# A change to a kernel

A Trainium2 kernel in raw Bass. Each change is traced through the code before it is run; then its result is given, and at the end why.

## The inputs

From the reference program:

~~~python
D_MODEL = 2048
BATCH = 1
SEQ = 256
DEPTH = 2
S5_WIDTH = D_MODEL // 2
S5_GROUP = 16
S5_GROUPS = S5_WIDTH // S5_GROUP
S5_STATE = 64
DA_HEADS = 8
DA_HEAD_DIM = 64
DA_V_DIM = 2 * DA_HEAD_DIM
DA_WIDTH = DA_HEADS * DA_V_DIM
E_IN = 2 * S5_WIDTH + 4 * DA_WIDTH
E_OUT = S5_WIDTH + DA_WIDTH
FOX_HEADS = 16
FOX_HEAD_DIM = D_MODEL // FOX_HEADS
FOX_WIDTH = FOX_HEADS * FOX_HEAD_DIM
O_IN = 4 * FOX_WIDTH + FOX_HEADS
Q_BLOCK = 128
N_EVEN = (DEPTH + 1) // 2
N_ODD = DEPTH // 2
EPS = 1e-6
kernel_name = "hybrid_s5_diffattn_fox_block"
~~~

The reference program's inputs, by name, type and shape:

~~~text
x: float32 [1, 256, 2048]
e_norm: float32 [1, 2048]
e_w_in: float32 [1, 2048, 6144]
e_w_out: float32 [1, 2048, 2048]
s5_lambda_re: float32 [1, 64, 64]
s5_lambda_im: float32 [1, 64, 64]
s5_log_dt: float32 [1, 64]
s5_b_re: float32 [1, 64, 64, 16]
s5_b_im: float32 [1, 64, 64, 16]
s5_c_re: float32 [1, 64, 16, 64]
s5_c_im: float32 [1, 64, 16, 64]
s5_d: float32 [1, 1024]
s5_w_glu: float32 [1, 1024, 1024]
s5_b_glu: float32 [1, 1024]
da_q_norm: float32 [1, 128]
da_k_norm: float32 [1, 128]
da_lambda_q1: float32 [1, 64]
da_lambda_k1: float32 [1, 64]
da_lambda_q2: float32 [1, 64]
da_lambda_k2: float32 [1, 64]
da_out_norm: float32 [1, 128]
o_norm: float32 [1, 2048]
o_w_in: float32 [1, 2048, 8208]
o_b_f: float32 [1, 16]
o_w_out: float32 [1, 2048, 2048]
fox_q_norm: float32 [1, 128]
fox_k_norm: float32 [1, 128]
~~~

## The kernel

This version passes the check below. Parts that the changes do not touch are left out, as marked.

~~~python
from contextlib import ExitStack
import math
import numpy as np
import concourse.bass as bass
from concourse import mybir
F32 = mybir.dt.float32
F32R = mybir.dt.float32r
I32 = mybir.dt.int32
ALU = mybir.AluOpType
ACT = mybir.ActivationFunctionType
AX = mybir.AxisListType
P = 128
T = 256
NT = T // P
D = 2048
KT = D // P
CW = 512
# ... lines 18 to 25 left out
NCH = T // HOP
TB = 8
TH = TB // 2
DA_PAIRS = 4
FOX_GROUPS = 4
FOX_HEADS = 4
# ... lines 32 to 70 left out
FOX_QKT = {20: 0, 22: 1, 24: 2, 26: 3}
# ... lines 72 to 81 left out
class Count:
    def __init__(self, sem):
        self.sem, self.base, self.local, self.it, self.per = sem, 0, 0, None, 0
    def enter(self, it, per):
        self.it, self.per, self.local = it, per, 0
    def leave(self, trips):
        assert self.local == self.per, (self.local, self.per)
        self.base += self.per * trips
        self.it, self.local = None, 0
    def inc(self, ins):
        ins.then_inc(self.sem, 1)
# ... lines 93 to 99 left out
def build(nc, d, out_dram):
    ctx = ExitStack()
    with ctx:
        def sb(name, shape, dt=F32):
            return ctx.enter_context(nc.sbuf_tensor(name, shape, dt))
        def sem(name):
            return ctx.enter_context(nc.semaphore(name))
        raw = sb("raw", [P, RING, UK * CW])
        wh = sb("wh", [P, RING, UK * CW], F32R)
        wl = sb("wl", [P, RING, UK * CW], F32R)
        xh = sb("xh", [P, KT, T], F32R)
        xl = sb("xl", [P, KT, T], F32R)
        with nc.sbuf_tensor("early", [P, 4, CT * T], F32) as early:
            pass
        yh = sb("yh", [P, KT, T], F32R)
        yl = sb("yl", [P, KT, T], F32R)
        res = sb("res", [P, NT, D])
        uz = sb("uz", [P, KT, T])
        scr = sb("scr", [P, SCR])
        con = sb("con", [P, CON])
        used = {"scr": 0, "con": 0}
        def carve(name, *shape, parts=P):
            buf = scr if name == "scr" else con
            n = int(np.prod(shape))
            at = used[name]
            used[name] += n
            assert used[name] <= (SCR if name == "scr" else CON), (name, used[name])
            v = buf[0:parts, at:at + n]
            if len(shape) == 2:
                v = v.rearrange("p (a b) -> p a b", a=shape[0])
            if len(shape) == 3:
                v = v.rearrange("p (a b c) -> p a b c", a=shape[0], b=shape[1])
            return v
        ident = carve("con", P)
        ones = carve("con", P)
        upto = carve("con", P)
        dist = carve("con", 3 * P)
        mask = carve("con", 3 * P)
# ... lines 138 to 164 left out
        cq = small_at(117, 4)
# ... lines 166 to 174 left out
        vz = carve("scr", NT, CW)
        qkt = carve("scr", 2, 2, T)
        s_sb = carve("scr", 4, 3 * P)
        p_t = carve("scr", 2, 3 * P)
        y_o = qkt.rearrange("p h b (t e) -> p h (b t) e", t=NT)[:, :, 0:NT, :]
        main0 = used["scr"]
        xin = carve("scr", TB, 2, P)
        prod = [carve("scr", 2, TH * NCH) for _ in range(2)]
        rot = [carve("scr", 2, TH * NCH) for _ in range(2)]
        hst = [carve("scr", 2, TH * NCH) for _ in range(2)]
        ba = carve("scr", 2, TB, HOP * 32)
        diag_d = carve("scr", 2, P)
# ... lines 187 to 202 stand in the diff
        rows_e = carve("scr", P, parts=16)
        rows = carve("scr", P, parts=37)
        lamr_r = carve("scr", P, parts=GP)
        lami_r = carve("scr", P, parts=GP)
        ldt_r = carve("scr", 2, 64, parts=GP)
# ... lines 208 to 213 left out
        assert used["scr"] <= main0
        used["scr"] = main0
        flat = carve("scr", main1 - main0)
        tab_t = [x.rearrange("p r n -> p (r n)").rearrange("p (i c) -> p i c", i=TB) for x in prod]
        bt = [flat[:, 4096 + 512 * k:4608 + 512 * k].rearrange("p (a h) -> p a h", a=GP) for k in range(2)]
        ca_t = [flat[:, 3072 + 640 * k:3072 + 640 * (k + 1)].rearrange("p (i k h) -> p i k h", i=TB, k=5)
                for k in range(2)]
        ba_t = [x.rearrange("p r n -> p (r n)").rearrange("p (i s h) -> p i s h", i=TB, s=HOP) for x in prod]
        phc = carve("scr", 4, GP + 2)
# ... lines 223 to 230 stand in the diff
        q_f, k_f, v_f, z_f = (fox[:, c] for c in range(4))
        keep = res.rearrange("p t n -> p (t n)")
        ca = keep[:, 0:2560].rearrange("p (r i k h) -> p r i (k h)", r=2, i=TB, k=5)
        near = keep[:, 2560:3584].rearrange("p (i n) -> p i n", i=TB)
# ... lines 235 to 237 left out
        bank = [ctx.enter_context(nc.psum_tensor(f"bank{i}", [P, CW], F32)) for i in range(8)]
        acc = [bank[0:2], bank[2:4]]
        trb, scb, xb, yb = bank[4], bank[5], bank[6], bank[7]
        out0_acc = [[xb, yb], acc[1], acc[0], acc[1]]
        raw_in = [sem(f"raw_in{i}") for i in range(RING)]
        raw_half, hi_half, lo_half, first_half = (sem(n) for n in ("raw_half", "hi_half", "lo_half", "first_half"))
        hi_done = sem("hi_done")
        lo_done = sem("lo_done")
        unit_used = sem("unit_used")
        acc_free = [sem("acc_free0"), sem("acc_free1")]
        x_in = [sem(f"x_in{k}") for k in range(UNITS)]
        rows_in, par_in, bc_in, s5_in, wf_in, res_in = (sem(n) for n in
            ("rows_in", "par_in", "bc_in", "s5_in", "wf_in", "res_in"))
        out_done = sem("out_done")
        pool_const, tile_ps, tile_hi, tile_lo = (sem(n) for n in
            ("pool_const", "tile_ps", "tile_hi", "tile_lo"))
        ssq_done, r_done, diag_done, rbc_ps, rbc_done = (sem(n) for n in
            ("ssq_done", "r_done", "diag_done", "rbc_ps", "rbc_done"))
        prm_rows, prm_ps, prm_ld, prm_exp, prm_ang, prm_trig = (sem(n) for n in
            ("prm_rows", "prm_ps", "prm_ld", "prm_exp", "prm_ang", "prm_trig"))
        c_ps_in, bc_b, bc_c, pw_done, zeros = (sem(n) for n in
            ("c_ps_in", "bc_b", "bc_c", "pw_done", "zeros"))
        tab_ang, tab_abs, tab_done = (sem(n) for n in ("tab_ang", "tab_abs", "tab_done"))
        u4_done, slopes = sem("u4_done"), sem("slopes")
        ba_done, ca_done, dd_done, steps_done = (sem(n) for n in
            ("ba_done", "ca_done", "dd_done", "steps_done"))
        t_ps, xin_sb, near_ps, near_sb, x_ps, x_read, h_done, y_ps = (sem(n) for n in
            ("t_ps", "xin_sb", "near_ps", "near_sb", "x_ps", "x_read", "h_done", "y_ps"))
        gelu_done, s5_hi, s5_lo, v_out = sem("gelu_done"), sem("s5_hi"), sem("s5_lo"), sem("v_out")
        qk_sq, qk_ss, qk_rn, qk_ready = sem("qk_sq"), sem("qk_ss"), sem("qk_rn"), sem("qk_ready")
        qkt_ps, qkt_sb, sc_ps, sc_max, p_exp, p_ready, pt_ps, pt_sb = (sem(n) for n in
# ... lines 269 to 275 stand in the diff
        x1_done, x1_kept, x1_ps, x1_hi, x1_lo, x1_ssq, r2_done, r2_sum = (sem(n) for n in
            ("x1_done", "x1_kept", "x1_ps", "x1_hi", "x1_lo", "x1_ssq", "r2_done", "r2_sum"))
        f_sbuf, f_tps = sem("f_sbuf"), sem("f_tps")
        wf_hi, wf_lo, f_ps, f_z, f_abs, f_exp1, f_ln, f_ls, c_ps, c_done = (sem(n) for n in
            ("wf_hi", "wf_lo", "f_ps", "f_z", "f_abs", "f_exp1", "f_ln", "f_ls", "c_ps", "c_done"))
        dve_link, act_link, pool_link = (Count(sem(n)) for n in ("dve_link", "act_link", "pool_link"))
        lambda_done = sem("lambda_done")
# ... lines 283 to 286 left out
        def fox_no(i, h):
            return FOX_HEADS * i + (2 * DA_PAIRS + h)
        def fox_score(i, h):
            return FOX_HEADS * i + (4 * DA_PAIRS + h)
        def s5_at(n, s, i):
            return s + 2 * UNITS * (n - 1 - i)
        def place(eng, at):
            return at if isinstance(at, int) else eng.snap(at)
# ... lines 295 to 298 left out
        def _(sp):
            def load(c, j, src):
                dst = raw[:, j % RING, :]
                if isinstance(c, int) and (c, j) == (0, 0):
# ... lines 303 to 310 left out
            def chunk(c, cols, rot_kt=0):
                for j in range(UNITS):
                    src = cols(j)
                    if isinstance(c, int):
# ... lines 315 to 318 left out
            def s5_cols(j):
                if c == 0:
                    q = slice(j * UK * P, (j + 1) * UK * P)
# ... lines 322 to 325 left out
            def pair_cols(w, base, width, j, at):
                v = unit_rows(w, UK * j)[:, :, base:base + 2 * width]
                return v.rearrange("p k (b s) -> p k b s", b=2)[:, :, :, bass.ds(at, 2 * HD)]
# ... lines 329 to 342 left out
            with sp.Fori(1, FOX_GROUPS) as i:
                for c in range(4):
                    at = sp.snap(i * CW + D * c)
                    for j in range(UNITS):
                        need = sp.snap(i * FOX_UNITS + (UNITS * (CH_FOX + c) + j - RING + 1))
                        sp.wait_ge(lo_done, need)
                        load(None, j, unit_rows(w_o, UK * j)[:, :, bass.ds(at, CW)])
# ... lines 350 to 355 left out
        def _(pe):
            def unit_ready(c, j):
                pe.wait_ge(lo_done, (c * UNITS) + (j + 1))
            def rows_unit(c, j, left, kts, pair, out=None):
                lh, ll = left
                unit_ready(c, j)
                end = isinstance(c, int) and (c, j) == (CH_END - 1, UNITS - 1)
# ... lines 363 to 365 left out
                for a, t in order:
# ... lines 367 to 373 left out
                    mm = nc.tensor.matmul(o, l_lo, w_hi, start=False, stop=last)
                    if end and (a, t) == (UK - 1, 0):
                        mm.then_inc(first_half, 1)
                mm.then_inc(unit_used, 1)
            def cols_unit(c, j, right, kt_of, banks, nk, width, late=False):
# ... lines 379 to 381 left out
                for a in range(nk):
# ... lines 383 to 389 left out
                    for n in range(width // P):
# ... lines 391 to 397 left out
                        mm = nc.tensor.matmul(o, w_lo, rh[:, kt, :], start=False, stop=last, skip_group_check=True)
                        if late and last and n == 3:
                            mm.then_inc(glu_half, 1)
                mm.then_inc(unit_used, 1)
            def chunk_start(pair, free):
                pe.wait_ge(acc_free[pair], free + 1)
            def qk_turn(a, h):
# ... lines 405 to 415 left out
                for b in range(2):
                    for t in range(NT):
                        at = b * T + h * HD
                        mm = nc.tensor.transpose(o[:, b * T + t * P:b * T + (t + 1) * P],
                                                 qk[:, t, at:at + HD], ident)
                mm.then_inc(qkt_ps, 1)
            def scores(a, h, comp):
# ... lines 423 to 430 left out
                for o, t, w in ((0, 1, T), (T, 0, P)):
                    mm = nc.tensor.matmul(scb[:, o:o + w], s_sb[:, 2 * h + comp, t * P:(t + 1) * P],
                                          qkt[:, h, 1, 0:w], start=True, stop=True)
                mm.then_inc(sc_ps, 1)
            def p_turn(a, h):
# ... lines 436 to 441 left out
                for b in range(3):
                    mm = nc.tensor.transpose(trb[:, b * P:(b + 1) * P],
                                             s_sb[:, 2 * h, b * P:(b + 1) * P], ident)
                mm.then_inc(pt_ps, 1)
            def values(a, h):
# ... lines 447 to 453 left out
                v = [vz[:, t, h * HD:(h + 1) * HD] for t in range(NT)]
                nc.tensor.matmul(scb[:, 0:P], p_t[:, h, 2 * P:3 * P], v[0], start=True, stop=True)
                nc.tensor.matmul(scb[:, P:2 * P], p_t[:, h, 0:P], v[0], start=True, stop=False)
                nc.tensor.matmul(scb[:, P:2 * P], p_t[:, h, P:2 * P], v[1], start=False, stop=True)\
                    .then_inc(pv_ps, 1)
            def y_turn(a, h):
# ... lines 460 to 463 left out
                o = (trb, scb)[h]
                for t in range(NT):
                    mm = nc.tensor.transpose(o[:, t * P:(t + 1) * P], y_o[:, h, t, :], ident)
                mm.then_inc(yt_ps, 1)
# ... lines 468 to 481 left out
            def fox_qk_turn(i, h):
# ... lines 483 to 488 left out
                for b, x in enumerate((q_f, k_f)):
                    for t in range(NT):
                        mm = nc.tensor.transpose(trb[:, b * T + t * P:b * T + (t + 1) * P],
                                                 x[:, t, h * HD:(h + 1) * HD], ident)
                mm.then_inc(qkt_ps, 1)
# ... lines 494 to 505 stand in the diff
                if h == 0:
                    pe.wait_ge(qkt_sb, fox_no(i, FOX_HEADS))
                else:
                    pe.wait_ge(pt_sb, fox_no(i, h))
                for b in range(3):
                    mm = nc.tensor.transpose(trb[:, b * P:(b + 1) * P], s_sb[:, h, b * P:(b + 1) * P], ident)
                mm.then_inc(pt_ps, 1)
# ... lines 513 to 522 left out
            def fox_y_turn(i, h):
                pe.wait_ge(y_ready, fox_no(i, h) + 2)
                pe.wait_ge(yt_lo, fox_no(i, h) + 1)
                for t in range(NT):
                    mm = nc.tensor.transpose(xb[:, t * P:(t + 1) * P], y_o[:, h % 2, t, :], ident)
                mm.then_inc(yt_ps, 1)
            def fox_early(i, s):
                if s in FOX_QKT:
                    fox_qk_turn(i, FOX_QKT[s])
# ... lines 532 to 542 left out
            def s5_turn(i, k):
# ... lines 544 to 555 left out
                for e in range(2):
                    for r in range(2):
                        at = (2 * e + r) * P
                        mm = nc.tensor.transpose(o[:, at:at + P], ba[:, r, 2 * k + e, :], ident)
                mm.then_inc(t_ps, 1)
            def s5_near(i, h):
# ... lines 562 to 566 left out
                for e in range(TH):
# ... lines 568 to 570 left out
                    mm = nc.tensor.matmul(o[0:32, at:at + 32], ident[:, 32 * e:32 * e + 32],
                                          diag_d[:, h, 32 * e:32 * e + 32], start=False, stop=True)
                mm.then_inc(near_ps, 1)
            def s5_in_x(i, h):
# ... lines 575 to 579 left out
                for e in range(TH):
                    t = TH * h + e
                    for r in range(2):
                        at = r * (TH * NCH) + e * NCH
                        mm = nc.tensor.matmul(o[:, at:at + NCH], xin[:, t, r, :], u4[:, TB * i + t, :], start=True, stop=True)
                mm.then_inc(x_ps, 1)
# ... lines 586 to 591 left out
            def s5_out_y(i, h):
                pe.wait_ge(h_done, 2 * i + (h + 1))
                for e in range(TH):
                    t = TH * h + e
                    for r in range(2):
                        mm = nc.tensor.matmul(xb[:, t * NCH + 1:(t + 1) * NCH], ca[:, r, t, 32:32 + P],
                                              hst[h][:, r, e * NCH:(e + 1) * NCH - 1], start=False, stop=r == 1,
                                              skip_group_check=True)
                if h:
                    mm.then_inc(y_ps, 1)
# ... lines 602 to 620 left out
            nc.tensor.transpose(xb[:, 0:16], rows_e, ident[0:16, 0:16]).then_inc(prm_ps, 1)
            def tiles(b):
# ... lines 623 to 625 left out
                for e in range(2):
                    for t in range(NT):
                        kt = 2 * b + e
                        mm = nc.tensor.transpose(bank[4 + b % 2][:, e * T + t * P:e * T + (t + 1) * P],
                                                 res[:, t, kt * P:(kt + 1) * P], ident)
                mm.then_inc(tile_ps, 1)
# ... lines 632 to 640 left out
            def c_turn(k):
# ... lines 642 to 645 left out
                for e in range(CT // 2):
                    a = CT // 2 * (k % 2) + e
                    mm = nc.tensor.transpose(bank[4 + k][:, e * P:(e + 1) * P],
                                             c_n[:, k // 2, a, :, :].rearrange("p g n -> p (g n)"), ident)
                mm.then_inc(c_ps_in, 1)
# ... lines 651 to 657 left out
            for c in range(2):
                chunk_start(c, 0)
                for j in range(UNITS):
# ... lines 661 to 665 left out
                    if c == 1 and j == 1:
                        pe.wait_ge(diag_done, 1)
                        nc.tensor.matmul(yb[:, 0:T], ones, rbc, start=True, stop=True).then_inc(rbc_ps, 1)
# ... lines 669 to 695 left out
            def x1_turn(n):
# ... lines 697 to 699 left out
                for b in range(2):
# ... lines 701 to 703 left out
                    for e in range(2):
                        for t in range(NT):
                            at = (2 * b + e) * P
                            mm = nc.tensor.transpose(o[:, e * T + t * P:e * T + (t + 1) * P],
                                                     x1_st[n % 2][:, t, at:at + P], ident)
                    mm.then_inc(x1_ps, 1)
# ... lines 710 to 723 left out
            def fox_gates():
                pe.wait_ge(wf_lo, 1)
                for kt in range(KT):
                    for x, first, last in ((xh, kt == 0, False), (xl, False, kt == KT - 1)):
                        mm = nc.tensor.matmul(yb[0:32, 0:T], wf2[:, kt, :], x[:, kt, :], start=first, stop=last)
                mm.then_inc(f_ps, 1)
            def fox_turn():
                pe.wait_ge(f_sbuf, 1)
                for t in range(NT):
                    mm = nc.tensor.transpose(yb[:, 400 + 32 * t:432 + 32 * t], f_sb[:, t * P:(t + 1) * P], ident[0:32, 0:32])
                mm.then_inc(f_tps, 1)
# ... lines 735 to 775 left out
            for n in range(4):
# ... lines 777 to 780 left out
                for j in range(UNITS):
                    if n == 0 and j == 0:
                        pe.wait_ge(yt_lo, fox_no(FOX_GROUPS - 1, 0) + 1)
                    if n == 0 and j >= UNITS - 2:
                        pe.wait_ge(yt_lo, fox_no(FOX_GROUPS - 1, 2 * (j - UNITS + 3)) + 1)
# ... lines 786 to 788 left out
        def split_hi(act, c, j):
# ... lines 790 to 792 left out
            act.wait_ge(unit_used, c * UNITS + (j - RING + 2)) if not (isinstance(c, int) and c * UNITS + j < RING) else None
            nc.scalar.activation(wh[:, j % RING, :], raw[:, j % RING, :], ACT.Copy).then_inc(hi_done, 1)
        def split_lo(dve, c, j):
# ... lines 796 to 798 left out
            nc.vector.tensor_tensor(wl[:, j % RING, :], raw[:, j % RING, :],
                                    wh[:, j % RING, :].bitcast(F32), ALU.subtract).then_inc(lo_done, 1)
        @block.scalar
        def _(act):
# ... lines 803 to 975 left out
            def qkt_out(a, h):
# ... lines 977 to 980 left out
                nc.scalar.activation(qkt[:, h, 1, :], o[:, T:2 * T], ACT.Copy, scale=g_qk[0][:, 1:2]).then_inc(qkt_sb, 1)
# ... lines 982 to 1058 left out
            def fox_cols(i, h):
                act.wait_ge(sc_max, fox_score(i, h) - 1)
                if isinstance(i, int) and i == 0 and h == 0:
                    act.wait_ge(c_done, 2)
                nc.scalar.activation(cq[:, 2 * (h % 2):2 * (h % 2) + 2].rearrange("p (a b) -> p a b", b=1),
                                     c_sb[:, :, bass.ds(place(act, FOX_HEADS * i + h), 1)], ACT.Copy).then_inc(fox_cq, 1)
            def fox_qkt_out(i, h):
                act.wait_ge(qkt_ps, fox_no(i, h) + 1)
                act.wait_ge(sc_ps, fox_score(i, h) - 1)
                if h == 0:
                    act.wait_ge(yt_ps, fox_no(i, 0))
                for b in range(2):
                    ins = nc.scalar.activation(qkt[:, h % 2, b, :], trb[:, b * T:(b + 1) * T], ACT.Copy,
                                               scale=g_qk[1][:, b:b + 1])
                ins.then_inc(qkt_sb, 1)
            def fox_exps(i, h):
                act.wait_ge(sc_max, fox_score(i, h) + 1)
                for t, o, w in ((0, T, P), (1, 0, T)):
                    ins = nc.scalar.activation(s_sb[:, h, o:o + w], s_sb[:, h, o:o + w], ACT.Exp,
# ... lines 1078 to 1084 left out
            def fox_yt_out(i, h):
                act.wait_ge(yt_ps, fox_no(i, h) + 1)
                kt = place(act, FOX_HEADS * i + h)
                nc.scalar.activation(yh[:, bass.ds(kt, 1), :], xb[:, 0:T].rearrange("p (a t) -> p a t", a=1), ACT.Copy)\
                    .then_inc(yt_hi, 1)
            def fox_early(i, s):
# ... lines 1091 to 1097 left out
                if s in FOX_QKT:
                    fox_qkt_out(i, FOX_QKT[s])
                    fox_cols(i, FOX_QKT[s])
# ... lines 1101 to 1157 left out
            def side(s):
                if s == 0:
                    x1_up(3)
                if s == 2:
                    act.wait_ge(wf_in, 16)
                    nc.scalar.activation(wf2[:, :, 0:16], wf, ACT.Copy).then_inc(wf_hi, 1)
# ... lines 1164 to 1166 left out
                if s == 10:
                    act.wait_ge(f_z, 1)
                    nc.scalar.activation(lsa, ls, ACT.Abs).then_inc(f_abs, 1)
                    act.wait_ge(f_abs, 1)
                    nc.scalar.activation(lsa, lsa, ACT.Exp, scale=-1.0).then_inc(f_abs, 1)
                if s == 11:
                    act.wait_ge(f_exp1, 1)
                    nc.scalar.activation(lsa, lsa, ACT.Ln).then_inc(f_ln, 1)
                if s == 13:
# ... lines 1176 to 1181 stand in the diff
                side(s)
            with act.Fori(1, FOX_GROUPS) as i:
                for s in range(FOX_UNITS):
                    split_hi(act, 4 * i + (CH_FOX + s // UNITS), s % UNITS + LEAD)
                    fox_late(i - 1, s, LATE_PT, LATE_YT)
                    fox_early(i, s)
            for n in range(4):
                for j in range(UNITS):
                    if UNITS * (CH_OUT1 + n) + j + LEAD < UNITS * CH_END:
                        split_hi(act, CH_OUT1 + n, j + LEAD)
                    if n == 0:
                        fox_late(FOX_GROUPS - 1, j, OUT1_PT, OUT1_YT)
# ... lines 1194 to 1200 left out
        def _(dve):
            def link(ins):
                dve_link.inc(ins)
                dve.wait_ge(dve_link.sem, dve_link.value())
# ... lines 1205 to 1211 left out
            def tiles_low(b):
                dve.wait_ge(tile_hi, 2 * b + 2)
                for e in range(2):
                    kt = 2 * b + e
                    v.scalar_tensor_tensor(out=xl[:, kt, :], in0=bank[4 + b % 2][:, e * T:(e + 1) * T],
                                           scalar=e_col[:, kt:kt + 1], in1=xh[:, kt, :].bitcast(F32),
                                           op0=ALU.mult, op1=ALU.subtract).then_inc(tile_lo, 1)
            tiles_low(0)
            for half, done, then in ((0, hi_half, lo_half), (1, hi_done, lo_done)):
                at = slice(half * CW, (half + 1) * CW)
                dve.wait_ge(done, 1)
                v.tensor_tensor(wl[:, 0, at], raw[:, 0, at], wh[:, 0, at].bitcast(F32), ALU.subtract).then_inc(then, 1)
# ... lines 1224 to 1226 left out
            def diagonal():
                dve.wait_ge(r_done, 1)
                dve.wait_ge(pool_const, 1)
                for t in range(NT):
                    ins = v.tensor_scalar(rbc[:, t * P:(t + 1) * P], ident, r_tok[:, t:t + 1], None, ALU.mult)
# ... lines 1232 to 1241 left out
            def turns():
# ... lines 1243 to 1247 left out
                link(v.tensor_scalar(n, th, 1.0 / TWO_PI, MAGIC, ALU.mult, ALU.add))
                link(v.tensor_scalar(n, n, -MAGIC, None, ALU.add))
                link(v.scalar_tensor_tensor(out=a, in0=n, scalar=-PI_A, in1=th, op0=ALU.mult, op1=ALU.add))
                link(v.scalar_tensor_tensor(out=a, in0=n, scalar=-PI_B, in1=a, op0=ALU.mult, op1=ALU.add))
                link(v.tensor_scalar(phr[:, :], a, 1.0 / TWO_PI, None, ALU.mult))
                link(v.tensor_copy(ph_hi, phr[:, :].bitcast(F32)))
                link(v.scalar_tensor_tensor(out=b, in0=ph_hi, scalar=-PI_A, in1=a, op0=ALU.mult, op1=ALU.add))
                link(v.scalar_tensor_tensor(out=b, in0=ph_hi, scalar=-PI_B, in1=b, op0=ALU.mult, op1=ALU.add))
                link(v.tensor_tensor(n, n, ph_hi, ALU.add))
                link(v.scalar_tensor_tensor(out=b, in0=n, scalar=-PI_C, in1=b, op0=ALU.mult, op1=ALU.add))
                link(v.tensor_scalar(ph_lo, b, 1.0 / TWO_PI, None, ALU.mult))
                link(v.tensor_tensor(turn, ph_hi, ph_lo, ALU.add))
                v.tensor_copy(ph_all, turn).then_inc(prm_ang, 1)
            def b_factors():
                link(v.tensor_tensor(t1, lr, lr, ALU.mult))
                link(v.tensor_tensor(t2, li, li, ALU.mult))
                link(v.tensor_tensor(den, t1, t2, ALU.add))
# ... lines 1265 to 1271 left out
                v.tensor_scalar(nr, pr[:, 1, :], -1.0, None, ALU.add)
# ... lines 1273 to 1275 left out
                link(v.tensor_tensor(kr, t1, t2, ALU.add))
# ... lines 1277 to 1279 left out
                link(v.tensor_tensor(ki, t1, t2, ALU.subtract))
                link(v.tensor_tensor(ki, ki, den, ALU.mult))
            def powers():
# ... lines 1283 to 1285 left out
                for k in (1, 2):
# ... lines 1287 to 1290 left out
                    link(v.tensor_tensor(pr[:, 2 * k, :], t1, t2, ALU.subtract))
# ... lines 1292 to 1307 left out
            def gains():
# ... lines 1309 to 1318 left out
                v.tensor_reduce(lt[:, 0:2], lamv[:, 0:4:2, :], AX.X, ALU.add).then_inc(lambda_done, 1)
# ... lines 1320 to 1412 left out
            def rotate_out(i, h):
# ... lines 1414 to 1422 left out
                v.tensor_tensor(hst[h][:, 1, :], a1[:, 1, :], a2[:, 0, :], ALU.add).then_inc(h_done, 1)
                dve.wait_ge(h_done, 2 * i + (h + 1))
            def s5_low(i):
                dve.wait_ge(s5_hi, i + 1)
                at = slice(2 * i, 2 * i + 2)
                v.tensor_tensor(yl[:, at, :], uz[:, at, :], yh[:, at, :].bitcast(F32), ALU.subtract).then_inc(s5_lo, 1)
# ... lines 1429 to 1449 left out
            def log_steps():
                dve.wait_ge(par_in, 16 * 12)
                v.tensor_copy(ldt_r, ldt_in.rearrange("p (a b) -> p a b", b=1).to_broadcast([GP, 2, 64])).then_inc(prm_rows, 1)
            def cols_out(c, at):
                dve.wait_ge(unit_used, UNITS * (c + 1) + 1)
                for half in range(2):
                    o = acc[c % 2][half][:, :].rearrange("p (a t) -> p a t", a=2)
                    ins = v.tensor_tensor(uz[:, at + 2 * half:at + 2 * half + 2, :], o,
                                          rbc.rearrange("p (a t) -> p a t", a=1).to_broadcast([P, 2, T]), ALU.mult)
# ... lines 1459 to 1473 left out
            def qk_squares(i, t):
                n = CW // 64
                dve.wait_ge(qk_sq, i * NT + (t + 1))
                link(v.tensor_reduce(ssn[:, t * n:(t + 1) * n].rearrange("p (a s) -> p a s", a=2),
                                     s_sb[:, 1:4:2, 0:T].rearrange("p a (s e) -> p a s e", e=64), AX.X, ALU.add))
                at = ssn[:, t * n:(t + 1) * n]
                v.tensor_scalar(at, at, 1.0 / 64, EPS, ALU.mult, ALU.add).then_inc(qk_ss, 1)
            def qk_norm(i, t):
# ... lines 1482 to 1485 left out
                v.tensor_tensor(x, x, rn.to_broadcast([P, n, 64]), ALU.mult).then_inc(qk_ready, 1)
            def score_in(a, k):
                dve.wait_ge(sc_ps, score_no(a, k) + 1)
                link(v.scalar_tensor_tensor(out=s_sb[:, k, :], in0=dist, scalar=slope[:, k // 2:k // 2 + 1],
                                            in1=scb[:, 0:3 * P], op0=ALU.mult, op1=ALU.add))
                v.tensor_reduce(nmax[:, 2 * k:2 * k + 1], s_sb[:, k, T:T + P], AX.X, ALU.max, negate=True)
                v.tensor_reduce(nmax[:, 2 * k + 1:2 * k + 2], s_sb[:, k, 0:T], AX.X, ALU.max, negate=True).then_inc(sc_max, 1)
            def combine(a, h):
# ... lines 1494 to 1497 left out
                for t, o, w in ((0, T, P), (1, 0, T)):
                    p1, p2 = s_sb[:, 2 * h, o:o + w], s_sb[:, 2 * h + 1, o:o + w]
                    ins = v.tensor_scalar(p2, p2, rec[:, k + 2 + t:k + 3 + t], None, ALU.mult)
                link(ins)
                for t, o, w in ((0, T, P), (1, 0, T)):
                    p1, p2 = s_sb[:, 2 * h, o:o + w], s_sb[:, 2 * h + 1, o:o + w]
                    ins = v.scalar_tensor_tensor(out=p1, in0=p1, scalar=rec[:, k + t:k + t + 1], in1=p2,
                                                 op0=ALU.mult, op1=ALU.subtract)
                ins.then_inc(p_ready, 1)
            def head_out(a, h):
# ... lines 1508 to 1511 left out
                for t in range(NT):
                    ins = v.scalar_tensor_tensor(out=y_o[:, h, t, :], in0=scb[:, t * P:(t + 1) * P],
                                                 scalar=scale[:, t:t + 1], in1=vz[:, t, T + h * HD:T + (h + 1) * HD],
                                                 op0=ALU.mult, op1=ALU.mult)
                ins.then_inc(y_ready, 1)
            def yt_low(a, h):
                n = head_no(a, h)
                dve.wait_ge(yt_hi, n + 1)
                kt = bass.ds(2 * a + (h + 8), 1)
                v.scalar_tensor_tensor(out=yl[:, kt, :], in0=(trb, scb)[h][:, 0:T].rearrange("p (a t) -> p a t", a=1),
                                       scalar=g_dao, in1=yh[:, kt, :].bitcast(F32),
                                       op0=ALU.mult, op1=ALU.subtract).then_inc(yt_lo, 1)
# ... lines 1524 to 1550 left out
                            if NORM_SLOT[t] == s:
                                qk_norm(i, t)
                        split_lo(dve, 2 * i + (CH_DA + c), j + LEAD)
            def fox_squares(i, b, t):
                m = 4 * (2 * b + t)
# ... lines 1556 to 1577 stand in the diff
                dve.wait_ge(pv_ps, fox_no(i, h) + 1)
                dve.wait_ge(yt_ps, fox_no(i, h) - 1)
                if h == 0:
                    dve.wait_ge(acc_free[1], 2 * i + (FREE_FOX + 3))
                scale = rec[:, 2 * h:2 * h + 2]
# ... lines 1583 to 1588 left out
            def fox_yt_low(i, h):
                dve.wait_ge(yt_hi, fox_no(i, h) + 1)
                kt = bass.ds(FOX_HEADS * i + h, 1)
                v.tensor_tensor(yl[:, kt, :], xb[:, 0:T].rearrange("p (a t) -> p a t", a=1),
                                yh[:, kt, :].bitcast(F32), ALU.subtract).then_inc(yt_lo, 1)
            def fox_early(i, s):
                if s in (UNITS + 1, UNITS + 2):
# ... lines 1596 to 1603 stand in the diff
                if s in at_yt:
                    fox_yt_low(i, at_yt[s])
                if s in at_pv:
                    fox_head_out(i, at_pv[s])
            for i in range(DA_PAIRS):
# ... lines 1609 to 1624 left out
            def glu_low(n):
                dve.wait_ge(glu_hi, n + 1)
                v.tensor_tensor(yl[:, n, :], uz[:, n, :], yh[:, n, :].bitcast(F32), ALU.subtract).then_inc(glu_lo, 1)
            def x1_low(n):
                for e in range(4):
                    kt = 4 * n + e
                    dve.wait_ge(x1_hi, 2 * (kt // 2) + 2)
                    v.scalar_tensor_tensor(out=xl[:, kt, :],
                                           in0=bank[4 + 2 * (n % 2) + e // 2][:, e % 2 * T:(e % 2 + 1) * T],
                                           scalar=o_col[:, kt:kt + 1], in1=xh[:, kt, :].bitcast(F32),
                                           op0=ALU.mult, op1=ALU.subtract).then_inc(x1_lo, 1)
            for n in range(4):
# ... lines 1637 to 1650 left out
                if n >= 2:
                    dve.wait_ge(x1_ps, 2 * (n - 1))
                    dve.wait_ge(x1_kept, n - 1)
                    dve.wait_ge(x1_ssq, 2 * (n - 1))
                for t in range(NT):
                    v.tensor_tensor(x1_st[n % 2][:, t, :], res[:, t, n * CW:(n + 1) * CW], out0_acc[n][t][:, :], ALU.add)\
                        .then_inc(x1_done, 1)
            dve.wait_ge(x1_ssq, 8)
            v.tensor_reduce(ssr, ss1, AX.X, ALU.add).then_inc(r2_sum, 1)
            def side(s):
                if s == 0:
                    x1_low(3)
                if s == 2:
                    dve.wait_ge(wf_hi, 1)
                    v.tensor_tensor(wf2[:, :, 16:32], wf, wf2[:, :, 0:16].bitcast(F32), ALU.subtract).then_inc(wf_lo, 1)
                if s == 9:
                    dve.wait_ge(f_tps, 1)
                    dve.wait_ge(r2_done, 1)
                    for part in range(2):
                        for t in range(NT):
                            at = 400 + 32 * t + 16 * part
                            ins = v.scalar_tensor_tensor(out=ls[:, t, :], in0=yb[:, at:at + 16], scalar=r2_tok[:, t:t + 1],
                                                         in1=ls[:, t, :] if part else bf, op0=ALU.mult, op1=ALU.add)
                        if part == 0:
                            link(ins)
                    ins.then_inc(f_z, 1)
# ... lines 1677 to 1690 stand in the diff
                    v.tensor_tensor(ls, ls, lsa, ALU.subtract).then_inc(f_ls, 1)
            for s in range(FOX_UNITS):
# ... lines 1693 to 1698 stand in the diff
                    split_lo(dve, 4 * i + (CH_FOX + s // UNITS), s % UNITS + LEAD)
                    fox_late(i - 1, s, LATE_PV, LATE_YT)
                    fox_early(i, s)
            dve_link.leave(FOX_GROUPS - 1)
            for n in range(4):
                for j in range(UNITS):
                    if UNITS * (CH_OUT1 + n) + j + LEAD < UNITS * CH_END:
                        split_lo(dve, CH_OUT1 + n, j + LEAD)
                    if n == 0:
                        fox_late(FOX_GROUPS - 1, j, OUT1_PV, OUT1_YT)
# ... lines 1709 to 1712 left out
                if n == 0:
                    dve.wait_ge(x1_kept, 4)
                for t in range(NT):
# ... lines 1716 to 1718 left out
                    v.tensor_tensor(at, at, acc[n % 2][t][:, :], ALU.add).then_inc(x1_done, 1)
        @block.gpsimd
        def _(pool):
            g = nc.gpsimd
            def link(ins):
                pool_link.inc(ins)
                pool.wait_ge(pool_link.sem, pool_link.value())
            link(g.memset(ident, 0.0))
            link(g.affine_select(out=ident, in_=ident, compare_op=ALU.not_equal, fill=1.0, base=0,
                                 pattern=[[-1, P]], channel_multiplier=1))
            g.memset(ones, 1.0).then_inc(pool_const, 1)
# ... lines 1730 to 1738 left out
            link(g.memset(mask, 0.0))
            link(g.memset(upto, 1.0))
            for o, w, base in ((0, T, P), (T, P, 0)):
                for m, fill in ((dist, FAR), (mask, -FAR)):
# ... lines 1743 to 1748 left out
            link(g.tensor_scalar(ssq, ssq, 1.0 / D, EPS, ALU.mult, ALU.add))
            g.tensor_tensor(r_tok, ssq, expo[:, 0:2], ALU.pow).then_inc(r_done, 1)
            def qk_norm(i, t):
                n = CW // 64
                pool.wait_ge(qk_ss, i * NT + (t + 1))
                at = slice(t * n, (t + 1) * n)
                g.tensor_tensor(rnn[:, at], ssn[:, at], expo[:, at], ALU.pow).then_inc(qk_rn, 1)
            def fox_norm(i, b, t):
# ... lines 1757 to 1761 left out
                g.tensor_tensor(x, x, rn.to_broadcast([P, 4, HD]), ALU.mult).then_inc(qk_ready, 1)
            def out_norm(a, h):
                pool.wait_ge(pv_ssq, head_no(a, h) + 1)
                link(g.tensor_tensor(sso[:, 2 * h:2 * h + 2], sso[:, 2 * h:2 * h + 2], eps, ALU.add))
# ... lines 1766 to 1778 left out
            for n in range(4):
                pool.wait_ge(x1_done, 2 * (n + 1))
                for t in range(NT):
                    ins = g.tensor_copy(res[:, t, n * CW:(n + 1) * CW], x1_st[n % 2][:, t, :])
                ins.then_inc(x1_kept, 1)
# ... lines 1784 to 1792 stand in the diff
                    for t in range(NT):
                        fox_norm(i, b, t)
            pool_link.leave(FOX_GROUPS - 1)
_INS = ["x", "e_norm", "e_w_in", "e_w_out", "s5_lambda_re", "s5_lambda_im", "s5_log_dt", "s5_b_re", "s5_b_im",
# ... lines 1797 to 1799 left out
def kernel(**inputs):
# ... lines 1801 to 1806 left out
    for name in _INS:
        a = _np.ascontiguousarray(inputs[name])
        arrays[f"in_{name}"] = a
        args[name] = nc.dram_tensor(f"in_{name}", a.shape, _mybir.dt.from_np(a.dtype), kind="ExternalInput").ap()
    out = nc.dram_tensor("out_dram", (1, T, D), F32, kind="ExternalOutput").ap()
# ... lines 1812 to 1814 left out
~~~

## The check

Each version is built for the chip and then run in the instruction-level simulator with its race detector on. The run must end, and the outputs must be finite and agree with the reference within bounds. A version can fail by a data race, a semaphore race, a deadlock, NaN or inf, wrong values, a read of memory that it has not written, or a refusal by the build. The simulator fills memory that was never written with NaN and refuses most reads of bytes that still belong to an earlier tile.

## Change 1, to the kernel above

~~~diff
--- before.py
+++ after.py
@@ -187,16 +187,16 @@
         used["scr"] += 256
         main1 = used["scr"]
         used["scr"] = main0
+        decay = carve("scr", FOX_GROUPS * FOX_HEADS, 3 * P)
+        used["scr"] = main0
         x1_st = [carve("scr", NT, CW) for _ in range(2)]
+        used["scr"] = main0 + FOX_GROUPS * FOX_HEADS * 3 * P
         sq = carve("scr", 2, CW)
         wf = lamv.rearrange("p a b -> p (a b)").rearrange("p (k n) -> p k n", k=KT)
         f_sb = carve("scr", T, parts=32)
         nct = carve("scr", T, parts=16)
-        nks = carve("scr", T)
-        sel = carve("scr", 16)
-        c_sb = carve("scr", NT, 16)
-        ls = carve("scr", NT, 16)
-        lsa = carve("scr", NT, 16)
+        assert used["scr"] <= main1
+        c_sb, ls, lsa = (vz[:, 0, 32 * k:32 * k + 32].rearrange("p (t n) -> p t n", t=NT) for k in range(3))
         used["scr"] = main0
         glu_s = carve("scr", CT, T)
         used["scr"] = 0
@@ -223,8 +223,6 @@
         with nc.sbuf_tensor("mg", [P, TB, NCH], F32) as mg:
             pass
         wf2 = sb("wf2", [P, KT, 32], F32R)
-        nck = wf2.rearrange("p a b -> p (a b)").rearrange("p (h t) -> p h t", h=2)
-        ones_r = sb("ones_r", [P, P], F32R)
         phr = sb("phr", [P, GP], F32R)
         ph_hi, ph_lo, mag_all, ph_all = (phc[:, k, 0:GP] for k in range(4))
         fox = uz.rearrange("p k t -> p (k t)").rearrange("p (c t n) -> p c t n", c=4, t=NT)
@@ -269,7 +267,9 @@
             ("qkt_ps", "qkt_sb", "sc_ps", "sc_max", "p_exp", "p_ready", "pt_ps", "pt_sb"))
         pv_ps, pv_ssq, pv_rn, y_ready, yt_ps, yt_hi, yt_lo = (sem(n) for n in
             ("pv_ps", "pv_ssq", "pv_rn", "y_ready", "yt_ps", "yt_hi", "yt_lo"))
-        fox_b, fox_cq, c_split = sem("fox_b"), sem("fox_cq"), sem("c_split")
+        rows_out, decay_done, fox_cq = (sem(n) for n in ("rows_out", "decay_done", "fox_cq"))
+        decay_in = [sem(f"decay_in{k}") for k in range(FOX_GROUPS)]
+        decay_rows = nc.dram_tensor("decay_rows", (FOX_GROUPS * FOX_HEADS, T), F32).ap()
         glu_half = sem("glu_half")
         glu_sig, glu_y0, glu_y, glu_hi, glu_lo, silu_done = (sem(n) for n in
             ("glu_sig", "glu_y0", "glu_y", "glu_hi", "glu_lo", "silu_done"))
@@ -494,12 +494,9 @@
             def fox_scores(i, h):
                 pe.wait_ge(qkt_sb, fox_no(i, h) + 1)
                 pe.wait_ge(sc_max, fox_score(i, h))
-                pe.wait_ge(fox_b, FOX_HEADS * i + (h + 1))
                 for o, t, w in ((0, 1, T), (T, 0, P)):
-                    nc.tensor.matmul(scb[:, o:o + w], qkt[:, h % 2, 0, t * P:(t + 1) * P],
-                                     qkt[:, h % 2, 1, 0:w], start=True, stop=False)
-                    mm = nc.tensor.matmul(scb[:, o:o + w], ones_r[:, :], nck[:, h % 2, 0:w],
-                                          start=False, stop=True)
+                    mm = nc.tensor.matmul(scb[:, o:o + w], qkt[:, h % 2, 0, t * P:(t + 1) * P],
+                                          qkt[:, h % 2, 1, 0:w], start=True, stop=True)
                 mm.then_inc(sc_ps, 1)
             def fox_p_turn(i, h):
                 pe.wait_ge(p_ready, fox_no(i, h) + 1)
@@ -1176,6 +1173,16 @@
                     act.wait_ge(c_ps, 1)
                     nc.scalar.activation(c_sb, yb[:, 64:96].rearrange("p (a b) -> p a b", a=2), ACT.Copy).then_inc(c_done, 1)
                     nc.scalar.mul(nct, yb[0:16, 128:384], -1.0).then_inc(c_done, 1)
+                if s == 13:
+                    act.wait_ge(c_done, 2)
+                    act.wait_ge(x1_kept, 4)
+                    act.dma_start(decay_rows, nct).then_inc(rows_out, 16)
+                if s == 14:
+                    act.wait_ge(rows_out, 16)
+                if s >= 14 and s < 14 + FOX_GROUPS:
+                    heads = slice(FOX_HEADS * (s - 14), FOX_HEADS * (s - 13))
+                    act.dma_start(decay[:, heads, 0:T], decay_rows[heads, :].rearrange("(a h) t -> a h t", a=1)
+                                  .to_broadcast([P, FOX_HEADS, T])).then_inc(decay_in[s - 14], 16)
             for s in range(FOX_UNITS):
                 split_hi(act, CH_FOX + s // UNITS, s % UNITS + LEAD)
                 fox_early(0, s)
@@ -1556,22 +1563,21 @@
                 dve.wait_ge(qk_sq, 4 * i + (2 * DA_PAIRS + 2 * b + t + 1))
                 link(v.tensor_reduce(ssn[:, m:m + 4], sq[:, t, :].rearrange("p (s e) -> p s e", e=HD), AX.X, ALU.add))
                 v.tensor_scalar(ssn[:, m:m + 4], ssn[:, m:m + 4], 1.0 / HD, EPS, ALU.mult, ALU.add).then_inc(qk_ss, 1)
-            def fox_keys(i, h):
-                dve.wait_ge(sc_ps, fox_score(i, h) - 1)
-                if isinstance(i, int) and i == 0 and h == 0:
-                    dve.wait_ge(c_split, 1)
-                v.tensor_scalar(nck[:, h % 2, :], nks, sel[:, bass.ds(FOX_HEADS * i + h, 1)], None, ALU.mult)\
-                    .then_inc(fox_b, 1)
             def fox_score_in(i, h):
                 dve.wait_ge(sc_ps, fox_score(i, h) + 1)
                 if h == 0:
                     dve.wait_ge(pt_ps, fox_no(i, 0))
                 dve.wait_ge(fox_cq, FOX_HEADS * i + (h + 1))
+                if isinstance(i, int):
+                    dve.wait_ge(decay_done, FOX_HEADS * i + (h + 1))
                 c = 2 * (h % 2)
-                v.scalar_tensor_tensor(out=s_sb[:, h, 0:T], in0=mask[:, 0:T], scalar=cq[:, c + 1:c + 2],
-                                       in1=scb[:, 0:T], op0=ALU.add, op1=ALU.add)
-                link(v.scalar_tensor_tensor(out=s_sb[:, h, T:T + P], in0=mask[:, T:T + P], scalar=cq[:, c:c + 1],
-                                            in1=scb[:, T:T + P], op0=ALU.add, op1=ALU.add))
+                at = bass.ds(FOX_HEADS * i + h, 1)
+                def one(x):
+                    return x.rearrange("p (a n) -> p a n", a=1)
+                v.scalar_tensor_tensor(out=one(s_sb[:, h, 0:T]), in0=decay[:, at, 0:T], scalar=cq[:, c + 1:c + 2],
+                                       in1=one(scb[:, 0:T]), op0=ALU.add, op1=ALU.add)
+                link(v.scalar_tensor_tensor(out=one(s_sb[:, h, T:T + P]), in0=decay[:, at, T:T + P], scalar=cq[:, c:c + 1],
+                                            in1=one(scb[:, T:T + P]), op0=ALU.add, op1=ALU.add))
                 v.tensor_reduce(nmax[:, 2 * h:2 * h + 1], s_sb[:, h, T:T + P], AX.X, ALU.max, negate=True)
                 v.tensor_reduce(nmax[:, 2 * h + 1:2 * h + 2], s_sb[:, h, 0:T], AX.X, ALU.max, negate=True).then_inc(sc_max, 1)
             def fox_head_out(i, h):
@@ -1596,8 +1602,6 @@
                     fox_squares(i, 0, s - UNITS - 1)
                 if s in (2 * UNITS + 1, 2 * UNITS + 2):
                     fox_squares(i, 1, s - 2 * UNITS - 1)
-                if s in FOX_QKT:
-                    fox_keys(i, FOX_QKT[s])
                 if s in FOX_SC:
                     fox_score_in(i, FOX_SC[s])
             def fox_late(i, s, at_pv, at_yt):
@@ -1677,14 +1681,6 @@
                 if s == 10:
                     dve.wait_ge(f_abs, 2)
                     v.tensor_scalar(lsa, lsa, 1.0, None, ALU.add).then_inc(f_exp1, 1)
-                if s == 14:
-                    link(v.memset(nks, 0.0))
-                    v.tensor_copy(ones_r[:, :], ones)
-                    v.tensor_tensor(sel, ident[:, 0:16], ident[:, 32:48], ALU.add)
-                    dve.wait_ge(c_done, 2)
-                    link(v.tensor_copy(nck[0:16, 0, :], nct))
-                    v.tensor_copy(nks[0:16, :], nck[0:16, 0, :].bitcast(F32))
-                    v.tensor_tensor(nks[32:48, :], nct, nck[0:16, 0, :].bitcast(F32), ALU.subtract).then_inc(c_split, 1)
                 if s == 12:
                     dve.wait_ge(f_ln, 1)
                     link(v.tensor_scalar(ls, ls, 0.0, None, ALU.min))
@@ -1693,6 +1689,7 @@
                 split_lo(dve, CH_FOX + s // UNITS, s % UNITS + LEAD)
                 fox_early(0, s)
                 side(s)
+            dve.wait_ge(decay_done, FOX_GROUPS * FOX_HEADS)
             with dve.Fori(1, FOX_GROUPS) as i:
                 dve_link.enter(i - 1, FOX_LINKS)
                 for s in range(FOX_UNITS):
@@ -1784,9 +1781,15 @@
             pool.wait_ge(r2_sum, 1)
             link(g.tensor_scalar(ssr, ssr, 1.0 / D, EPS, ALU.mult, ALU.add))
             g.tensor_tensor(r2_tok, ssr, expo[:, 0:2], ALU.pow).then_inc(r2_done, 1)
+            def fox_decay(n):
+                pool.wait_ge(decay_in[n // FOX_HEADS], 16)
+                g.tensor_tensor(decay[:, n, T:T + P], decay[:, n, 0:P], mask[:, T:T + P], ALU.add)
+                g.tensor_tensor(decay[:, n, P:T], decay[:, n, P:T], mask[:, P:T], ALU.add).then_inc(decay_done, 1)
             for b in range(2):
                 for t in range(NT):
                     fox_norm(0, b, t)
+                for n in range(FOX_HEADS) if b == 0 else range(FOX_HEADS, FOX_GROUPS * FOX_HEADS):
+                    fox_decay(n)
             with pool.Fori(1, FOX_GROUPS) as i:
                 pool_link.enter(i - 1, FOX_POOL_LINKS)
                 for b in range(2):
~~~

### Trace

1. The diff, hunk by hunk.
   - scr carving: new `decay` [P,16,384] at main0. `x1_st` stays at main0. `sq`, `f_sb`, `nct` move to main0+6144. `nks` and `sel` go. `c_sb`, `ls`, `lsa` move into `vz[:, 0, 0:96]`.
   - `nck` (over wf2) and `ones_r` go.
   - Semaphores: `fox_b`, `c_split` go; `rows_out`, `decay_done`, `decay_in[0..3]` and DRAM `decay_rows` (16,256) come.
   - PE `fox_scores`: the `fox_b` wait and the ones matmul go; one matmul per range of scb.
   - ACT `side`: DMA out of `nct` at s=13, four broadcast DMAs at s=14..17.
   - DVE: `fox_keys`, its call and the s=14 block go. `fox_score_in` reads `decay` in place of `mask`. A wait for `decay_done` 16 precedes the loop.
   - Pool: `fox_decay(n)`, 4 calls after b=0 and 12 after b=1.

2. Does the carve fit main1? `TB=8`, `TH=4`. The `ba` transpose blocks are P wide, so HOP*32=128, HOP=4 and NCH=64. Offsets from main0: xin 0..2048, prod to 3072, rot to 4096, hst to 5120, ba to 7168, diag_d to 7424, then `+= 256` gives 7680. The new carve: 6144 + sq 1024 + f_sb 256 + nct 256 = 7680. The assert holds with equality. SBUF as a whole loses `ones_r`.

3. The DMAs overwrite `x1_st` (offsets 0..2048, which heads 0 to 5 touch). Who may still read it? Pool copies it to res: ACT waits `x1_kept` 4. PE transposes it: `x1_up(3)` on ACT at s=0 needs their PSUM result. ACT's own square sums increment `x1_ssq`, which DVE waits at 8 before `r2_sum`; Pool then gives `r2_done`, DVE gives `f_z`, and ACT waits `f_z` at s=10. The s=13 code therefore follows all three readers by semaphore chains. Heads 6 to 15 lie over prod, rot, hst and ba, S5 data consumed before GLU and out0, which precede the x1 chain. No reader is left open.

4. `sq` now lies on ba's second half and `f_sb` on diag_d. Their S5 readers on PE finish before x1 squares and fox gates start, since x1 needs out0, which needs the GLU of the S5 output. Hidden early uses of `sq` are left out.

5. `c_sb`, `ls`, `lsa` in vz: slices 0..32, 32..64, 64..96, each reshaped to [P,2,16], the old shape. DA `values` and `head_out` read vz, and Fox takes v and z from `uz` through `v_f`, `z_f`. The first write is `ls` at s=9, after the DA pairs and out0. The printed Fox lines write no vz, so `c_sb` survives to the last `fox_cols`.

6. `nct` to DRAM. ACT writes `nct` with `c_done` 2, and ACT itself waits `c_done` 2 before `act.dma_start(decay_rows, nct)`: [16,256] both sides. At s=14 it waits `rows_out` 16, one DMA, full count. The Trainium skill's page "DMA: Bandwidth & Descriptors" says a DMA reading another's output needs that completion wait, which is exactly what stands here. Trips: s=14 heads 0:4, s=15 4:8, s=17 12:16. FOX_QKT reaches s=26, so these steps exist. Each has its own semaphore, so no two transfers can mix in one count.
   The source is [1,4,256] broadcast to [128,4,256]; the destination `decay[:, heads, 0:T]` has partitions in dim 0 and inner step 1. A repeated source is allowed.

7. `fox_decay(n)` waits `decay_in[n // 4]` 16: n=0 uses 0, n=7 uses 1, n=15 uses 3. The first op writes T:T+P from 0:P plus `mask[:, T:T+P]`; the second changes P:T in place. Their writes are disjoint, and the second does not touch 0:P, so the order of the two cannot alter values. Both are SBUF on GpSimd, legal. Only the second increments: could the first be unfinished? The PSUM page calls the GpSimd queue strict FIFO, and each core serves its own 16 partitions of both instructions, all eight cores joining in completion. The second's completion covers the first.

8. Is the causal mask complete? Range 0:T is query tile 1, base P: key j is allowed for j <= P+p, so j<128 needs no mask and P:T gets it. Range T:T+P is tile 0 with base 0 and receives its mask. Columns 0:P stay -c_key. The sum (decay + cq) + scb equals the former scores plus -c_key, mask and c_q; the former hi/lo rank product supplied the same -c_key.

9. `fox_score_in`: `decay[:, at, 0:T]` is [P,1,256], `one(scb)` and `one(s_sb)` match; tile 0 uses [P,1,128]. One PSUM tensor input, scalar in SBUF: legal. Group 0: h=0 waits `decay_done` 1, h=3 waits 4. Groups 1 to 3 are covered by 16 before the loop. `decay_done` rises on Pool only, in order. DVE reads 0:P, DMA data, through Pool's wait, which is transitive.

10. Can these waits close a cycle? Pool runs fox_norm b=0 (squares at s=9,10), decay 0..3 (ACT s=14), fox_norm b=1 (DVE squares at s=17,18), then decay 4..15 (ACT up to s=17). ACT up to s=17 needs f_z, f_exp1 and c_ps, whose Pool input `r2_done` is earlier in Pool's program. DVE's group 0 scores need only decay 0..3, already issued before norm b=1. At the final wait for 16, DVE has given every `qk_ss` of group 0, so Pool can finish. No cycle appears.

11. Removed waits. PE's `fox_b` was for nck only; scb reuse still has `sc_max`, qkt still has `qkt_sb`. DVE's `c_done` wait protected nct; c_sb reaches DVE only through cq and `fox_cq`. ACT's yb reads at s=13 precede its `qkt_sb` increments that PE waits. `fox_keys` had no link, so FOX_LINKS still agrees; the s=14 links fell outside the counted loop.

12. Forecast: nothing traced fails. The riskiest new access is the broadcast DMA onto `x1_st`, closed by `act.wait_ge(x1_kept, 4)` with the `x1_ssq`/`f_z` chain. The remaining doubt lies in hidden users of the moved `sq` and vz. The version should pass.

Verdict before the run: it passes the check (chance of passing: 83 in 100).

### Result

The version passed the check.

## Why change 1 passed

A near version failed with a semaphore race:

~~~text
SemaphoreRace: Pool (I-9038) waits for semaphore $189 decay_in >= 16, which can be met by Activation (I-6529) (incremented it to 16) and also by Activation (I-6533) (incremented it to 32): on hardware the wait may pass after either.
~~~

From that version to this one:

~~~diff
--- before.py
+++ after.py
@@ -268,5 +268,6 @@
         pv_ps, pv_ssq, pv_rn, y_ready, yt_ps, yt_hi, yt_lo = (sem(n) for n in
             ("pv_ps", "pv_ssq", "pv_rn", "y_ready", "yt_ps", "yt_hi", "yt_lo"))
-        rows_out, decay_in, decay_done, fox_cq = (sem(n) for n in ("rows_out", "decay_in", "decay_done", "fox_cq"))
+        rows_out, decay_done, fox_cq = (sem(n) for n in ("rows_out", "decay_done", "fox_cq"))
+        decay_in = [sem(f"decay_in{k}") for k in range(FOX_GROUPS)]
         decay_rows = nc.dram_tensor("decay_rows", (FOX_GROUPS * FOX_HEADS, T), F32).ap()
         glu_half = sem("glu_half")
@@ -1182,5 +1183,5 @@
                     heads = slice(FOX_HEADS * (s - 14), FOX_HEADS * (s - 13))
                     act.dma_start(decay[:, heads, 0:T], decay_rows[heads, :].rearrange("(a h) t -> a h t", a=1)
-                                  .to_broadcast([P, FOX_HEADS, T])).then_inc(decay_in, 16)
+                                  .to_broadcast([P, FOX_HEADS, T])).then_inc(decay_in[s - 14], 16)
             for s in range(FOX_UNITS):
                 split_hi(act, CH_FOX + s // UNITS, s % UNITS + LEAD)
@@ -1782,5 +1783,5 @@
             g.tensor_tensor(r2_tok, ssr, expo[:, 0:2], ALU.pow).then_inc(r2_done, 1)
             def fox_decay(n):
-                pool.wait_ge(decay_in, 16 * (n // FOX_HEADS + 1))
+                pool.wait_ge(decay_in[n // FOX_HEADS], 16)
                 g.tensor_tensor(decay[:, n, T:T + P], decay[:, n, 0:P], mask[:, T:T + P], ALU.add)
                 g.tensor_tensor(decay[:, n, P:T], decay[:, n, P:T], mask[:, P:T], ALU.add).then_inc(decay_done, 1)
~~~

The place most likely to break is the hand-over of four broadcast DMAs from ACT to Pool. ACT issues them at s=14 to 17 and waits for none of them to complete before the next, so several may be in flight together. Pool's `fox_decay` reads heads 0 to 3 after the first, 4 to 7 after the second, and so on.

This version gives each transfer its own count: `.then_inc(decay_in[s - 14], 16)` pairs with `pool.wait_ge(decay_in[n // FOX_HEADS], 16)`. A value of 16 can then mean only that transfer.

The near version raised one `decay_in` from all four and waited for `16 * (n // FOX_HEADS + 1)`. Its message names the wait for 16, met by I-6529 (to 16) and by I-6533 (to 32). These are the first two broadcasts: the message names `decay_in`, only the four broadcasts raise it, and 16 and 32 are the counts of the first and the second.

The deciding rule comes from the message, and the Trainium skill's page "DMA: Bandwidth & Descriptors" agrees. A DMA's increment arrives in parts from up to 16 engines, so with a shared semaphore a later DMA's early parts can fill the earlier one's count.

The overwrite of `x1_st` stays safe through `act.wait_ge(x1_kept, 4)` and the `f_z` wait at s=10. The DRAM read-back stays safe through `act.wait_ge(rows_out, 16)`.

The trace in hindsight. The forecast was right. Step 6 decided it: "Each has its own semaphore, so no two transfers can mix in one count" is exactly the point on which the near version failed, and step 7 paired the indices correctly for n=0, 7 and 15.

The recount gives 7680 for both carves, and `x1_st` covers heads 0 to 5. Step 3 rested on the left-out body of `x1_up(3)`, step 4 on left-out uses of `sq`, and step 5 partly on left-out readers of `vz`. The pass settles these doubts for the simulator; a chip was not run.

To carry over. When several DMAs, none waited for before the next is issued, feed a consumer that starts on each part, check that every part in flight has its own semaphore, waited for at its full count, and that the consumer's index selects the matching one, because rising thresholds on one shared semaphore do not identify which transfer landed.
